# A change to a kernel

A Trainium2 kernel in raw Bass. Each change is traced through the code before it is run; then its result is given, and at the end why.

## The inputs

From the reference program:

~~~python
D_MODEL = 1024
BATCH = 1
SEQ = 256
DEPTH = 1
GRID_W = 64
CTX_LEN = 256
NORM_EPS = 1e-6
ROPE_BASE = 10000.0
MASK_VALUE = -1e30
DA_HEADS = 4
DA_HEAD_DIM = 64
Q_BLOCK = 128
WA_HEADS = 8
WA_KV_HEADS = 2
WA_GROUP = WA_HEADS // WA_KV_HEADS
WA_HEAD_DIM = 64
WINDOW = 128
BAND_BLOCK = WINDOW
QA_COLS = DA_HEADS * 2 * DA_HEAD_DIM
KA_COLS = DA_HEADS * 2 * DA_HEAD_DIM
VA_COLS = DA_HEADS * 2 * DA_HEAD_DIM
QB_COLS = WA_HEADS * WA_HEAD_DIM
KB_COLS = WA_KV_HEADS * WA_HEAD_DIM
VB_COLS = WA_KV_HEADS * WA_HEAD_DIM
IN_COLS = QA_COLS + KA_COLS + VA_COLS + QB_COLS + KB_COLS + VB_COLS
SPLIT_POINTS = [QA_COLS, QA_COLS + KA_COLS, QA_COLS + KA_COLS + VA_COLS,
                QA_COLS + KA_COLS + VA_COLS + QB_COLS,
                QA_COLS + KA_COLS + VA_COLS + QB_COLS + KB_COLS]
DA_OUT = DA_HEADS * 2 * DA_HEAD_DIM
WA_OUT = WA_HEADS * WA_HEAD_DIM
MIX_WIDTH = DA_OUT + WA_OUT
N_EXPERTS = 32
TOP_K = 4
D_EXPERT = 1024
SWIGLU_LIMIT = 7.0
MOBA_HEADS = 8
def setup_inputs(seed=0):
    out = dict(first_inputs(seed))
    for name, value in second_inputs(seed + 1).items():
        if name != "x":
            out[name + "_2"] = value
    return out
def setup_inputs(seed=0):
    import zlib
    import numpy as np
    out = dict(_drawn_inputs(seed))
    spreads = {}
    factors = {'norm1_g': 2.961,
     'lam_k1': 8.0,
     'lam_q2': 8.0,
     'sink': 64.0,
     'b_router': 3.815,
     'b_gate_up': 8.0,
     'b_down': 22.104,
     'norm_mem_2': 3.091,
     'ffn_conv_b_2': 3.446,
     'subln_g': 3.0,
     'swa_sinks_2': 4.478}
    for name, (base, spread) in spreads.items():
        noise = np.random.default_rng([zlib.crc32(name.encode()), seed]).standard_normal(out[name].shape)
        drawn = base * np.exp(spread * noise) if base else spread * noise
        out[name] = __import__('jax').numpy.asarray(drawn.astype(out[name].dtype))
    for name, factor in factors.items():
        out[name] = (out[name] * factor).astype(out[name].dtype)
    return out
~~~

## The kernel

This version passes the check below. Parts that the changes do not touch are left out, as marked.

~~~python
from contextlib import ExitStack
import numpy as np
import concourse.bass as bass
from concourse import mybir
F32 = mybir.dt.float32
I32 = mybir.dt.int32
U32 = mybir.dt.uint32
ALU = mybir.AluOpType
ACT = mybir.ActivationFunctionType
AX = mybir.AxisListType
P = 128
D = 1024
KC = D // P
T = 256
TT = T // P
GRID_W = 64
EPS = 1e-6
HD = 64
QK_SCALE = HD ** -0.5
MEM_SCALE = P ** -0.5
MASKED = -1e30
LAM_INIT = 0.2
N_EXPERTS = 32
TOP_K = 4
SLOTS = 64
ROUNDS_MORE = T // SLOTS - 1
D_EXPERT = 1024
FFN = 2816
FC = FFN // P
SWIGLU_LIMIT = 7.0
SWIGLU_ALPHA = 1.702
NUM_BUCKETS = 32
RING = 6
SLOT = 4096
UNITS_EXPERT = 6
SMALL = [("ident", 128), ("tri", 128), ("cos", T), ("sin", T), ("wmask", 2 * P), ("iota_slot", 128),
# ... lines 37 to 40 left out
SMALL_AT = {}
SMALL_N = 0
# ... lines 43 to 45 left out
AT_X = 0
AT_HX = 2048
AT_YT = 6144
AT_QA, AT_KA, AT_QB, AT_KB, AT_VA, AT_VB = 8192, 9216, 11264, 12288, 13312, 15360
AT_CS, AT_ROW = 15872, 16128
AT_SQ, AT_R, AT_SH, AT_T1 = 16384, 17408, 17920, 18432
AT_E, AT_MEM, AT_PT = 18944, 20992, 23040
AT_BUCKET, AT_BROW = 18944, 23552
AT_HX2, AT_HX2TM = 2048, 4096
AT_XG, AT_SGT, AT_S, AT_SG, AT_SEL = 6144, 7168, 7424, 7680, 7936
AT_KME, AT_VME, AT_BIAS, AT_BGU, AT_BDN = 8192, 9216, 10240, 13312, 15360
AT_G, AT_LIN, AT_SIGM, AT_U, AT_A, AT_AT, AT_Y = 16384, 16896, 17408, 17920, 18432, 18944, 19456
AT_PICK, AT_GT, AT_LAM = 19968, 20224, 23040
AT_SQ2 = 24320
AT_H, AT_QMB, AT_KMB = 2048, 6144, 7168
AT_VMB, AT_VSW, AT_KSW, AT_QSW, AT_QME = 13312, 14336, 14592, 15104, 16128
AT_S2, AT_E2, AT_P2, AT_PT2, AT_OMB = 17152, 18176, 19200, 20224, 21248
AT_OSW, AT_OME = 6144, 7168
AT_GMB, AT_GSW, AT_GME = 4096, 22272, 10240
AT_MERGED, AT_MIX, AT_SQ3 = 13312, 15360, 17408
AT_FT, AT_UB, AT_GELU, AT_SQ4 = 4096, 9728, 11776, 12288
ARENA = 25088
def build(nc, io, out):
    ctx = ExitStack()
    with ctx:
        def sb(name, shape, dt=F32):
            return ctx.enter_context(nc.sbuf_tensor(name, shape, dt))
        def sem(name):
            return ctx.enter_context(nc.semaphore(name))
        ring = sb("ring", [P, RING, SLOT])
        small = sb("small", [P, SMALL_N])
        arena = sb("arena", [P, ARENA])
# ... lines 78 to 105 left out
        ps = ctx.enter_context(nc.psum_tensor("ps", [P, 8, 512], F32))
        bias_rows = nc.dram_tensor("bias_rows", [16, 512], F32)
        def col(name):
            at, width = SMALL_AT[name]
            return small[:, at:at + width]
        def buf(at, *shape):
            n = 1
            for s in shape:
                n *= s
            v = arena[:, at:at + n]
            if len(shape) == 2:
                return v.rearrange("p (a b) -> p a b", a=shape[0])
            if len(shape) == 3:
                return v.rearrange("p (a b c) -> p a b c", a=shape[0], b=shape[1])
            return v
        def slot(u, a):
            return ring[:, u % RING, :].rearrange("p (a n) -> p a n", a=a)
# ... lines 123 to 149 left out
        h, k_me, v_me = buf(AT_H, KC, T), buf(AT_KME, 4, T), buf(AT_VME, TT, 512)
# ... lines 151 to 176 left out
        proj_mm, proj_dve, proj_act = sem("proj_mm"), sem("proj_dve"), sem("proj_act")
        sc_mm, max_set, exp_set, p_set = sem("sc_mm"), sem("max_set"), sem("exp_set"), sem("p_set")
# ... lines 179 to 191 left out
        kv_mm, kv_act = sem("kv_mm"), sem("kv_act")
# ... lines 193 to 200 left out
            def __init__(self, pre):
                self.gather_mm, self.x_ready = sem(pre + "gather_mm"), sem(pre + "x_ready")
                self.s_ready, self.sel_ready = sem(pre + "s_ready"), sem(pre + "sel_ready")
                self.sg_ready, self.h_free = sem(pre + "sg_ready"), sem(pre + "h_free")
                self.g_ready, self.sig_ready = sem(pre + "g_ready"), sem(pre + "sig_ready")
                self.u_ready, self.a_ready = sem(pre + "u_ready"), sem(pre + "a_ready")
                self.at_mm, self.at_ready = sem(pre + "at_mm"), sem(pre + "at_ready")
                self.sgt_mm, self.sgt_ready = sem(pre + "sgt_mm"), sem(pre + "sgt_ready")
                self.y_ready, self.round_done = sem(pre + "y_ready"), sem(pre + "round_done")
                self.shifted = sem(pre + "shifted")
        MAIN, MORE = MoeSems("m_"), MoeSems("f_")
        more_full = [sem(f"more_full{i}") for i in range(RING)]
        MAIN.units, MAIN.units0, MAIN.full, MAIN.full0 = moe_units, 0, slot_full, lambda u: filled(u)
        MORE.units, MORE.units0, MORE.full, MORE.full0 = more_units, 1, more_full, lambda u: 16
        def blocks(w, c0, width):
            return w.rearrange("(k p) n -> p k n", p=P)[:, :, c0:c0 + width]
        def rows(w, k0, nk):
            return w.rearrange("(k p) n -> p k n", p=P)[:, k0:k0 + nk, :]
        w_mod, w_in, w_out = io["w_mod"][0], io["w_in"][0], io["w_out"][0]
        w_in2, w_kv, w_out2 = io["w_in_2"][0], io["w_mem_kv_2"][0], io["w_out_2"][0]
        w_up, w_down2 = io["w_ffn_up_2"][0], io["w_ffn_down_2"][0]
        w_gu, w_dn = io["w_gate_up"][0], io["w_down"][0]
        first = [blocks(w_mod, 512 * u, 512) for u in range(4)]
        U_IN = len(first)
        first += [blocks(w_in, 512 * u, 512) for u in range(4)] + [blocks(w_in, 2048, 256)]
        U_MOD2 = len(first)
        first += [blocks(w_mod, 512 * u, 512) for u in range(4, 12)]
        U_OUT = len(first)
        first += [blocks(w_out, 512 * u, 512) for u in range(2)]
        U_KV = len(first)
        first += [blocks(w_kv, 512 * u, 512) for u in range(2)]
        U_MOE = len(first)
        U_C = U_MOE + UNITS_EXPERT * N_EXPERTS
        V_IN = U_C
        second = [blocks(w_in2, 512 * u, 512) for u in range(4)] + [blocks(w_in2, 2048, 256)]
        second += [blocks(w_in2, 2304 + 512 * u, 512) for u in range(7)]
        V_BR = U_C + len(second)
        second += [rows(io[n][0], 0, 4) for n in ("w_branch_moba_2", "w_branch_swa_2", "w_branch_mem_2")]
        V_OUT = U_C + len(second)
        second += [blocks(w_out2, 512 * u, 512) for u in range(2)]
        V_UP = U_C + len(second)
        second += [blocks(w_up, 512 * u, 512) for u in range(FC // 2)]
        V_DN = U_C + len(second)
        second += [rows(w_down2, 4 * u, min(4, FC - 4 * u)) for u in range((FC + 3) // 4)]
        def unit_dst(u, src):
            n = 1
            for s in src.shape[1:]:
                n *= s
            return ring[:, u % RING, 0:n].rearrange("p (k n) -> p k n", k=src.shape[1])
        def filled(u):
            return 16 * (u // RING + 1)
        JOBS = ([("qa", 0), ("qa", 1)] + [("ka", i) for i in range(4)] + [("va", i) for i in range(4)]
                + [("qb", 0), ("qb", 1), ("kb", 0), ("kb", 1), ("vb", 0)])
        ROPED = [i for i, (n, _) in enumerate(JOBS) if n[0] in "qk"]
        COPIED = [i for i, (n, _) in enumerate(JOBS) if n[0] in "kv"]
        EARLY = 10
        def upto(jobs, n):
            return sum(j <= n for j in jobs)
        N_DA, N_AT = 8, 16
        def step_a(a):
            return (a // 4, a % 4) if a < N_DA else ((a - N_DA) % 2, (a - N_DA) // 2)
        def p_upto(a):
            return a + 1 if a < N_DA else N_DA + 2 * (a - N_DA + 1)
        TURNS = []
# ... lines 265 to 268 left out
                    TURNS.append(("p", a - 1, 1))
            if a in (7, 11):
                TURNS.append(("y", a // 8, 0))
        def turn(kind, a, c=0):
            return TURNS.index((kind, a, c))
        ADA_STEP = 5
        def ada_at(a):
            return 4 + a - ADA_STEP if ADA_STEP <= a < ADA_STEP + 8 else None
        C_JOBS = ([("qmb", 0), ("qmb", 1), ("kmb", 0), ("kmb", 1),
                   ("vmb", 0), ("vmb", 1), ("qsw", 0), ("qsw", 1), ("ksw", 0), ("vsw", 0), ("qme", 0), ("qme", 1)]
                  + [("gate", i) for i in range(12)])
        C_EARLY, N_C = 6, 24
        def c_filler(a):
            return C_EARLY + a if a < 14 else (C_EARLY + a - 2 if 16 <= a < 20 else None)
        def step_c(a):
            kind, j, qt = a // 8, a % 8 // 2, a % 2
            return kind, j, qt, (T if kind == 2 else P * (qt + 1)), (1 if kind == 2 else 2)
        NORM1, NORM_MEM, NORM2, NORM_FINAL, NORM_PRE, NORM_POST, NORM_FFN, NORM_LAST = range(8)
        def chain(engine, done):
            count = [0]
            def link(ins):
                count[0] += 1
                ins.then_inc(done, 1)
                engine.wait_ge(done, count[0])
            return link
        block = ctx.enter_context(nc.Block())
        freed = [(ada_mm, n + 1) for n in range(4)]
        freed += [(proj_mm, 2), (proj_mm, 6), (proj_mm, 10), (proj_mm, 12), (proj_mm, 15)]
        freed += [(ada_mm, n + 1) for n in range(4, 12)] + [(out_mm, 2), (out_mm, 4)]
        freed += [(kv_mm, 2), (kv_mm, 4)]
        freed += [(moe_units, n + 1) for n in range(UNITS_EXPERT * N_EXPERTS)]
        freed += [(c_mm, 2 * n + 2) for n in range(12)]
        freed += [(br_mm, 4 * n + 4) for n in range(3)] + [(mix_mm, 2), (mix_mm, 4)]
        freed += [(up_mm, 2 * n + 2) for n in range(FC // 2)] + [(dn_mm, n + 1) for n in range((FC + 3) // 4)]
        @block.sync
        def _(sp):
            def load(u, dst, src):
                if u >= RING:
                    sp.wait_ge(*freed[u - RING])
                sp.dma_start(dst, src).then_inc(slot_full[u % RING], 16)
            gu_rows = w_gu.rearrange("e (k p) n -> e p k n", p=P)
            dn_rows = w_dn.rearrange("e (k p) n -> e p k n", p=P)
            def expert_unit(e, q):
                if q < 4:
                    return slot(U_MOE + q, 2), gu_rows[e, :, 2 * q:2 * q + 2, :]
                return slot(U_MOE + q, 4), dn_rows[e, :, 4 * (q - 4):4 * (q - 4) + 4, :]
# ... lines 315 to 341 left out
        def bias_loads(engine, group, landed):
            for qt in range(TT):
                keys, at = P * (qt + 1), P * qt
                for quad in range(4):
                    q_last = P * qt + 32 * quad + 31
                    src = bass.AP(bias_rows, 512 * 8 * group + T - 1 - q_last, [[1, 32], [512, 8], [1, keys]])
                    engine.dma_start(bias[32 * quad:32 * quad + 32, :, at:at + keys], src).then_inc(landed, 16)
        BIAS_LOADS = 4 * TT
        @block.gpsimd
        def _(pool):
            nc.gpsimd.memset(ones[:], 1.0).then_inc(ones_set, 1)
            nc.gpsimd.memset(cs, 0.0).then_inc(cs_zero, 1)
            pool.wait_ge(pv_mm, N_AT)
            nc.gpsimd.memset(b_gu, 0.0).then_inc(bgu_zero, 1)
            pool.wait_ge(c_max, 8)
            bias_loads(pool, 1, sw_bias_in)
        @block.tensor
        def _(pe):
            def mm(out_, lhsT, rhs, start, stop, **kw):
                return nc.tensor.matmul(out_, lhsT, rhs, start=start, stop=stop, **kw)
# ... lines 362 to 365 left out
            def sum_squares(norm, src, bank, width):
                for k in range(KC):
                    pe.wait_ge(sq_set, KC * norm + k + 1)
                    mm(ps[:, bank, 0:width], ones[:], src[:, k % 2, :], k == 0, k == KC - 1).then_inc(sq_used, 1)
# ... lines 370 to 372 left out
            def ada_rows(n, bank):
                u = n if n < 4 else U_MOD2 + n - 4
                w = slot(u, KC)
                pe.wait_ge(slot_full[u % RING], filled(u))
                if n:
                    pe.wait_ge(ada_row, n)
                for k in range(KC):
                    for j in range(4):
                        last = mm(ps[32 * j:32 * j + 32, bank, 0:P], cs[:, k, :], w[:, k, P * j:P * j + P],
                                  k == 0, k == KC - 1)
                last.then_inc(ada_mm, 1)
            def ada_turn(n, bank):
                pe.wait_ge(ada_row, n + 1)
                if n:
                    pe.wait_ge(ada_col, n)
                nc.tensor.transpose(ps[:, bank, 0:P], modrow[:, n % 2, :], ident).then_inc(ada_t, 1)
# ... lines 389 to 395 left out
            def project(n):
                name, i = JOBS[n]
                if n >= 2:
                    pe.wait_ge(proj_dve, upto(ROPED, n - 2))
                    if upto(COPIED, n - 2):
                        pe.wait_ge(proj_act, upto(COPIED, n - 2))
                bank = n % 2
                u = U_IN + {"qa": 0, "ka": 1, "va": 2, "qb": 3, "kb": 4, "vb": 4}[name]
                pe.wait_ge(slot_full[u % RING], filled(u))
                w = ring[:, u % RING, 0:2048].rearrange("p (k n) -> p k n", k=KC) if u == U_IN + 4 else slot(u, KC)
                def normed(k):
                    if n == 0:
                        pe.wait_ge(hx_x, k + 1)
                    if n == 2:
                        pe.wait_ge(hx_c, k + 1)
                if name in ("qa", "qb"):
                    for c in range(2):
                        m = 2 * i + c
                        for k in range(KC):
                            if c == 0:
                                normed(k)
                            last = mm(ps[:, bank, T * c:T * c + T], w[:, k, P * m:P * m + P], hx[:, k, 0:T],
                                      k == 0, k == KC - 1)
                elif name == "ka":
                    for k in range(KC):
                        normed(k)
                        last = mm(ps[:, bank, :], w[:, k, P * i:P * i + P], hx[:, k, :], k == 0, k == KC - 1)
                elif name == "kb":
                    for k in range(KC):
                        for half in range(2):
                            last = mm(ps[HD * half:HD * half + HD, bank, :], w[:, k, HD * i:HD * i + HD], hx[:, k, :],
                                      k == 0, k == KC - 1)
                elif name == "va":
                    for k in range(KC):
                        last = mm(ps[:, bank, :], hx[:, k, P * i:P * i + P], w[:, k, :], k == 0, k == KC - 1)
                else:
                    for t in range(4):
                        for k in range(KC):
                            last = mm(ps[:, bank, P * t:P * t + P], hx[:, k, P * t:P * t + P], w[:, k, P:2 * P],
                                      k == 0, k == KC - 1)
                last.then_inc(proj_mm, 1)
            for n in range(EARLY):
                project(n)
            def scores(a):
                qt, j = step_a(a)
                b = a % 2
                if a == 0:
                    pe.wait_ge(proj_dve, upto(ROPED, EARLY - 1))
                    pe.wait_ge(proj_act, upto(COPIED, EARLY - 1))
                    pe.wait_ge(ada_col, 4)
                    pe.wait_ge(ms_set, NORM_MEM + 1)
                if a == N_DA:
                    pe.wait_ge(proj_dve, len(ROPED))
                    pe.wait_ge(proj_act, len(COPIED))
                if a >= 2:
                    pe.wait_ge(exp_set, 2 * (a - 1))
                for c in range(2):
                    half = slice(HD * c, HD * c + HD)
                    q = (qa if a < N_DA else qb)[half, j, P * qt:P * qt + P]
                    k = ka[half, j, :] if a < N_DA else kb[half, j // 2, :]
                    last = mm(ps[:, 4 + 2 * b + c, :], q, k, True, True)
                last.then_inc(sc_mm, 1)
            def turn_bank(kind, a, c=0):
                n = turn(kind, a, c)
                if n:
                    pe.wait_ge(pt_set, n)
                src = y_da if kind == "y" else e_a[:, a % 2, c]
                if kind == "y":
                    pe.wait_ge(yda_set, a + 1)
                else:
                    pe.wait_ge(p_set, p_upto(a) if a < N_DA else p_upto(a - 1) + c + 1)
                for kt in range(4):
                    last = nc.tensor.transpose(ps[:, 2, P * kt:P * kt + P], src[:, P * kt:P * kt + P], ident)
                last.then_inc(pt_mm, 1)
            def values(a):
                qt, j = step_a(a)
                pe.wait_ge(pt_set, turn("p", a, int(a >= N_DA)) + 1)
                if a < N_DA:
                    if a == 4:
                        pe.wait_ge(ov_set, 1)
                    for kt in range(4):
                        last = mm(ps[:, 3, P * j:P * j + P], pT_a[a % 2][:, 0, kt, :], va[:, kt, P * j:P * j + P],
                                  kt == 0, kt == 3)
                else:
                    if a == N_DA:
                        pe.wait_ge(ov_set, 2)
                    else:
                        pe.wait_ge(pv_set, a - N_DA)
                    kv = j // 2
                    for kt in range(4):
                        for c in range(2):
                            last = mm(ps[HD * c:HD * c + HD, 3, 0:P], vb[:, kt, HD * kv:HD * kv + HD],
                                      pT_a[a % 2][:, c, kt, :], kt == 0, kt == 3)
                last.then_inc(pv_mm, 1)
            for a in range(N_AT + 2):
                if a < N_AT:
                    scores(a)
                if EARLY + a < len(JOBS):
                    project(EARLY + a)
                if ada_at(a) is not None:
                    if a == ADA_STEP:
                        pe.wait_ge(proj_dve, len(ROPED))
                        pe.wait_ge(proj_act, len(COPIED))
                    else:
                        ada_turn(ada_at(a) - 1, 0)
                    ada_rows(ada_at(a), 1)
                if a == ADA_STEP + 8:
                    ada_turn(11, 0)
                if 1 <= a <= N_AT:
                    turn_bank("p", a - 1)
                if a >= 2:
                    values(a - 2)
                if N_DA < a <= N_AT:
                    turn_bank("p", a - 1, 1)
                if a in (7, 11):
                    turn_bank("y", a // 8)
            def memory_job(n):
                u, i, bank = U_KV + n // 2, n % 2, 6 + n % 2
                w = slot(u, KC)
                if n == 0:
                    pe.wait_ge(exp_set, 2 * N_AT)
                    pe.wait_ge(mem_set, KC)
                if n >= 2:
                    pe.wait_ge(kv_act, n - 1)
                pe.wait_ge(slot_full[u % RING], filled(u))
                if n < 2:
                    for c in range(2):
                        m = 2 * i + c
                        for k in range(KC):
                            last = mm(ps[:, bank, T * c:T * c + T], w[:, k, P * m:P * m + P], memT[:, k, :],
                                      k == 0, k == KC - 1)
                else:
                    for k in range(KC):
                        last = mm(ps[:, bank, :], memT[:, k, P * i:P * i + P], w[:, k, :], k == 0, k == KC - 1)
                last.then_inc(kv_mm, 1)
            pe.wait_ge(ada_col, 12)
            pe.wait_ge(pt_set, len(TURNS))
            pe.wait_ge(pv_set, N_AT - N_DA)
            for n in range(4):
                u = U_OUT + n // 2
                w = slot(u, KC)
                pe.wait_ge(slot_full[u % RING], filled(u))
# ... lines 538 to 540 left out
                    m = 2 * (n % 2) + c
                    for k in range(KC):
                        last = mm(ps[:, n % 2, T * c:T * c + T], w[:, k, P * m:P * m + P], yT[:, k, :],
                                  k == 0, k == KC - 1)
                last.then_inc(out_mm, 1)
            sum_squares(NORM2, sq2, 2, T)
            memory_job(0)
            for t in range(TT):
                for k in range(KC):
                    if t == 0:
                        pe.wait_ge(hx2_set, k + 1)
                    last = mm(ps[:, 3, 32 * t:32 * t + 32], hx2[:, k, P * t:P * t + P],
                              col("w_router")[:, 32 * k:32 * k + 32], k == 0, k == KC - 1)
# ... lines 554 to 557 left out
                if n >= 2:
                    pe.wait_ge(tm_set, n - 1)
                for c in range(4):
                    last = nc.tensor.transpose(ps[:, n % 2, P * c:P * c + P], hx2[:, 4 * half + c, P * t:P * t + P],
                                               ident)
                last.then_inc(tm_mm, 1)
            memory_job(1)
            pe.wait_ge(route_set, 1)
            for t in range(TT):
                mm(ps[:, 4, 32 * t:32 * t + 32], col("tri"), chosen[:, t, :], True, t == 0)
                if t:
                    mm(ps[:, 4, 32 * t:32 * t + 32], ones[:], chosen[:, 0, :], False, True)
            for t in range(TT):
                last = mm(ps[:, 4, 64:96], ones[:], chosen[:, t, :], t == 0, t == TT - 1)
            last.then_inc(rank_mm, 1)
            for t in range(TT):
                last = nc.tensor.transpose(ps[0:32, 5, P * t:P * t + P], gates[:, t, 0:N_EXPERTS], ident)
            last.then_inc(gt_mm, 1)
            memory_job(2)
            memory_job(3)
            pe.wait_ge(gt_set, 1)
            pe.wait_ge(bdn_in, 16)
            pe.wait_ge(most_set, 1)
            pe.wait_ge(kv_act, 4)
            for m in range(KC):
                mm(ps[:, 4 + m // 2, T * (m % 2):T * (m % 2) + T], b_dn[0:N_EXPERTS, P * m:P * m + P], gates_t[:],
                   m % 2 == 0, False, skip_group_check=True)
            pe.wait_ge(ms_set, NORM2 + 1)
            pe.wait_ge(tm_set, 4)
            pe.wait_ge(log_set, 1)
            pe.wait_ge(bgu_in, 16)
            def round_pe(S, r):
                def gather(half):
                    for c in range(4):
                        for t in range(TT):
                            last = mm(ps[:, 2, P * c:P * c + P], hx2tm[:, t, P * (4 * half + c):P * (4 * half + c) + P],
                                      s_hot[:, t].rearrange("p a b -> p (a b)"), t == 0, t == TT - 1)
                    last.then_inc(S.gather_mm, 1)
                def combine():
                    for c in range(4):
                        for half in range(2):
                            m = 4 * half + c
                            rows_ = slice(SLOTS * half, SLOTS * half + SLOTS)
                            last = mm(ps[:, 4 + m // 2, T * (m % 2):T * (m % 2) + T], y_e[rows_, P * c:P * c + P],
                                      sgt[rows_, :], False, False, skip_group_check=True)
                    return last
# ... lines 604 to 665 left out
            def if_more(engine):
                engine.wait_ge(most_set, 1)
                return engine.If(engine.value_load(most_i[0:1, 0:1], min_val=0, max_val=T) > SLOTS)
# ... lines 669 to 673 left out
            C_UNIT = {"qmb": (V_IN, 0), "kmb": (V_IN + 1, 0), "vmb": (V_IN + 2, 0),
# ... lines 675 to 725 left out
            def turn_c(a):
                kind, j, qt, keys, heads = step_c(a)
                if a >= 1:
                    pe.wait_ge(c_pts, a)
                pe.wait_ge(c_p, a + 1)
                nk = keys // P
                for c in range(heads):
                    for kt in range(nk):
                        at = P * (nk * c + kt)
                        last = nc.tensor.transpose(ps[:, 2, at:at + P], p_c[:, a % 2, c, P * kt:P * kt + P], ident)
                last.then_inc(c_pt, 1)
# ... lines 737 to 825 left out
        def _(act):
            A = nc.scalar.activation
# ... lines 828 to 837 left out
            A(lamv[:, 2:4], lamv[:, 0:2], ACT.Exp).then_inc(lame_set, 1)
            def square(norm, k, dst, src):
                if k >= 2:
                    act.wait_ge(sq_used, KC * norm + k - 1)
                A(dst, src, ACT.Square).then_inc(sq_set, 1)
            def root(norm):
                act.wait_ge(ms_set, norm + 1)
                A(nrm[:, 1], nrm[:, 0], ACT.Sqrt).then_inc(root_set, 1)
# ... lines 846 to 853 left out
            A(rope1, shuf, ACT.Sqrt).then_inc(root_set, 1)
            def ada_copy(n, bank):
                act.wait_ge(ada_mm, n + 1)
                if n >= 2:
                    act.wait_ge(ada_t, n - 1)
                A(modrow[:, n % 2], ps[:, bank, 0:P], ACT.Copy).then_inc(ada_row, 1)
            for n in range(4):
                ada_copy(n, 5)
# ... lines 862 to 870 left out
            def copy_job(n):
                name, i = JOBS[n]
                if n not in COPIED:
                    return
                act.wait_ge(proj_mm, n + 1)
                if name in ("ka", "kb"):
                    dst = ka if name == "ka" else kb
                    act.wait_ge(proj_dve, upto(ROPED, n))
                    A(dst[:, i, T:2 * T], ps[:, n % 2, T:2 * T], ACT.Copy).then_inc(proj_act, 1)
                elif name == "va":
                    A(va[:, i], ps[:, n % 2, :], ACT.Copy).then_inc(proj_act, 1)
                else:
                    A(vb, ps[:, n % 2, :].rearrange("p (a b) -> p a b", a=4), ACT.Copy).then_inc(proj_act, 1)
            for n in range(EARLY):
                copy_job(n)
            act.wait_ge(subln_set, 1)
            act.wait_ge(bias_out, 16)
            def copy_turn(kind, s, c=0):
                act.wait_ge(pt_mm, turn(kind, s, c) + 1)
                src = ps[:, 2, :].rearrange("p (a b) -> p a b", a=4)
                if kind == "y":
                    A(yT[:, 0:4, P * s:P * s + P], src, ACT.Copy, scale=subln_s[:, 0:1]).then_inc(pt_set, 1)
                else:
                    if s >= 2:
                        act.wait_ge(pv_mm, s - 1)
                    A(pT_a[s % 2][:, c], src, ACT.Copy).then_inc(pt_set, 1)
            for a in range(N_AT + 2):
                if a < N_AT:
                    b, j = a % 2, step_a(a)[1]
                    act.wait_ge(max_set, a + 1)
                    if a >= 2:
                        act.wait_ge(pt_mm, turn("p", a - 2, int(a - 2 >= N_DA)) + 1)
                    for c in range(2):
                        A(e_a[:, b, c], ps[:, 4 + 2 * b + c, :], ACT.Exp, bias=negm[:, b, c:c + 1], scale=QK_SCALE,
                          accum_out=esum[:, b, c:c + 1]).then_inc(exp_set, 1)
                    if a >= N_DA:
                        for c in range(2):
                            A(esink[:, b, c:c + 1], col("sink")[:, 2 * j + c:2 * j + c + 1], ACT.Exp,
                              bias=negm[:, b, c:c + 1]).then_inc(sinkexp_set, 1)
                if a in (6, 10):
                    act.wait_ge(oms_set, a // 6 if a == 6 else 2)
                    A(oss[:], oss[:], ACT.Sqrt).then_inc(oroot_set, 1)
                if EARLY + a < len(JOBS):
                    copy_job(EARLY + a)
                if ada_at(a) is not None:
                    ada_copy(ada_at(a), 1)
                if 1 <= a <= N_AT:
                    copy_turn("p", a - 1)
                if a - 2 in (3, 7):
                    act.wait_ge(pv_mm, a - 1)
                    if a - 2 == 7:
                        act.wait_ge(pt_mm, turn("y", 0) + 1)
                    A(y_da, ps[:, 3, :], ACT.Copy).then_inc(ov_set, 1)
                    act.wait_ge(ov_set, (a - 2) // 4 + 1)
                    A(o_sq, y_da, ACT.Square).then_inc(osq_set, 1)
                if a - 2 >= N_DA:
                    qt, j = step_a(a - 2)
                    act.wait_ge(pv_mm, a - 1)
                    A(yT[:, 4 + j, P * qt:P * qt + P], ps[:, 3, 0:P], ACT.Copy).then_inc(pv_set, 1)
                if N_DA < a <= N_AT:
                    copy_turn("p", a - 1, 1)
                if a in (7, 11):
                    copy_turn("y", a // 8)
            act.wait_ge(pv_mm, N_AT)
            act.dma_start(b_dn[0:N_EXPERTS], io["b_down"][0]).then_inc(bdn_in, 16)
            act.wait_ge(bias_out, 16)
            bias_loads(act, 0, bias_in)
            for k in range(KC):
                act.wait_ge(x1_set, k + 1)
                square(NORM2, k, sq2[:, k % 2], xT[:, k])
            root(NORM2)
            def copy_memory(n):
                act.wait_ge(kv_mm, n + 1)
                dst = k_me[:, 2 * n:2 * n + 2] if n < 2 else v_me[:, n - 2]
                src = ps[:, 6 + n % 2, :]
                A(dst, src.rearrange("p (a b) -> p a b", a=2) if n < 2 else src, ACT.Copy).then_inc(kv_act, 1)
            for k in range(KC):
                act.wait_ge(hx2_pre, k + 1)
                A(hx2[:, k], hx2[:, k], ACT.Identity, bias=modcol[:, 24 + k, 0:1]).then_inc(hx2_set, 1)
            act.wait_ge(bgu_zero, 1)
            act.dma_start(b_gu[0:N_EXPERTS], io["b_gate_up"][0]).then_inc(bgu_in, 16)
            for n in range(4):
                act.wait_ge(tm_mm, n + 1)
                A(hx2tm[:, n // 2, 512 * (n % 2):512 * (n % 2) + 512], ps[:, n % 2, :], ACT.Copy).then_inc(tm_set, 1)
            act.wait_ge(top_set, 1)
            for t in range(TT):
                A(top_e[:, t], top_v[:, t, 0:TOP_K], ACT.Exp, bias=top_n[:, t:t + 1],
                  accum_out=top_s[:, t:t + 1]).then_inc(tope_set, 1)
            copy_memory(0)
            act.wait_ge(gt_mm, 1)
            A(gates_t[:], ps[0:N_EXPERTS, 5, 0:T], ACT.Copy).then_inc(gt_set, 1)
            copy_memory(1)
            copy_memory(2)
            copy_memory(3)
            def round_act(S, r):
                A(y_e, small[:, SMALL_AT["cos"][0]:SMALL_AT["cos"][0] + 512], ACT.Copy, scale=0.0).then_inc(S.y_ready, 1)
                A(sgt, cos, ACT.Copy, scale=0.0).then_inc(S.sgt_ready, 1)
                def copy_gather(half, n):
                    act.wait_ge(S.gather_mm, n)
                    A(xg[:, 4 * half:4 * half + 4, :], ps[:, 2, :].rearrange("p (a b) -> p a b", a=4),
                      ACT.Copy).then_inc(S.x_ready, 1)
                for half in range(2):
                    copy_gather(half, r * 34 + (half + 1))
                with act.Fori(0, N_EXPERTS // 2) as i:
                    for j in range(2):
                        e = i * 2 + j
                        act.wait_ge(S.g_ready, r * 32 + (e + 1))
                        A(sig_e, g_e, ACT.Sigmoid, scale=SWIGLU_ALPHA).then_inc(S.sig_ready, 1)
                        act.wait_ge(S.sgt_mm, r * 32 + (e + 1))
                        A(sgt, ps[:, 3, 0:T], ACT.Copy).then_inc(S.sgt_ready, 1)
                        if j == 1:
                            for half in range(2):
                                copy_gather(half, r * 34 + (i * 2 + (half + 3)))
                        act.wait_ge(S.at_mm, r * 32 + (e + 1))
                        A(aT_e, ps[:, 2, :].rearrange("p (a b) -> p a b", a=4), ACT.Copy).then_inc(S.at_ready, 1)
                        act.wait_ge(S.units, (r * N_EXPERTS + e) * UNITS_EXPERT + (UNITS_EXPERT + S.units0))
                        A(y_e, ps[:, 3, :], ACT.Copy).then_inc(S.y_ready, 1)
                act.wait_ge(S.round_done, r + 1)
            round_act(MAIN, 0)
# ... lines 990 to 993 left out
            def copy_c(n):
# ... lines 995 to 1005 left out
                else:
                    to = {"qmb": q_mb, "kmb": k_mb, "qsw": q_sw, "ksw": k_sw, "qme": q_me}[name]
                    dst, src = to[:, 2 * i:2 * i + 2], pair
                A(dst, src, ACT.Copy).then_inc(c_act, 1)
            for k in range(KC):
                act.wait_ge(x2_pre, k + 1)
# ... lines 1012 to 1082 left out
        def _(dve):
            V = nc.vector
# ... lines 1085 to 1108 left out
            def inverse_rms(norm, bank):
                dve.wait_ge(sq_used, KC * (norm + 1))
                V.tensor_scalar(nrm[:, 0], ps[:, bank, 0:T], 1.0 / D, EPS, ALU.mult, ALU.add).then_inc(ms_set, 1)
                dve.wait_ge(root_set, norm + 1)
                link(V.reciprocal(rinv, nrm[:, 1]))
            def times(dst, src, g):
                return V.scalar_tensor_tensor(dst, src, g, rinv, ALU.mult, ALU.mult)
            def ada_columns(n, bank):
                dve.wait_ge(ada_t, n + 1)
                src = ps[:, bank, 0:P].rearrange("p (j v) -> p j v", j=4)[:, :, 0:2]
                b_mod = col("b_mod")[:, 4 * n:4 * n + 4].unsqueeze(2).to_broadcast([P, 4, 2])
                V.tensor_tensor(modcol[:, 4 * n:4 * n + 4, :], src, b_mod, ALU.add).then_inc(ada_col, 1)
# ... lines 1121 to 1135 left out
            def rope(n):
                if n not in ROPED:
                    return
                name, i = JOBS[n]
                dve.wait_ge(proj_mm, n + 1)
                if name in ("qa", "qb"):
                    w, dst = 2 * T, (qa if name == "qa" else qb)[:, 2 * i:2 * i + 2]
                else:
                    w, dst = T, (ka if name == "ka" else kb)[:, i:i + 1, 0:T]
                nt = w // T
                def wide(x):
                    return x.rearrange("p (a b) -> p a b", a=nt)
                if n:
                    dve.wait_ge(proj_dve, upto(ROPED, n - 1))
                V.tensor_tensor(wide(rope1[:, 0:w]), wide(ps[:, n % 2, 0:w]),
                                cos.unsqueeze(1).to_broadcast([P, nt, T]), ALU.mult)
                link(V.stream_shuffle(shuf[:, 0:w], ps[:, n % 2, 0:w], swap16))
                link(V.tensor_tensor(wide(shuf[:, 0:w]), wide(shuf[:, 0:w]),
                                     sin.unsqueeze(1).to_broadcast([P, nt, T]), ALU.mult))
                V.tensor_tensor(dst, wide(rope1[:, 0:w]), wide(shuf[:, 0:w]), ALU.add).then_inc(proj_dve, 1)
            for n in range(EARLY):
                rope(n)
            def maxima(a):
# ... lines 1159 to 1167 left out
                if a < N_DA:
                    V.tensor_scalar(negm[:, b], mx[:, b], -QK_SCALE, None, ALU.mult).then_inc(max_set, 1)
                else:
                    link(V.scalar_tensor_tensor(mx[:, b], mx[:, b], QK_SCALE, col("sink")[:, 2 * j:2 * j + 2], ALU.mult,
                                                ALU.max))
                    V.tensor_scalar(negm[:, b], mx[:, b], -1.0, None, ALU.mult).then_inc(max_set, 1)
            def normalise(s):
                b = s % 2
                dve.wait_ge(exp_set, 2 * (s + 1))
                if s < N_DA:
                    link(V.reciprocal(rsum[:, b], esum[:, b]))
                    link(V.tensor_tensor(fneg[:], rsum[:, b, 1:2], neg_lam, ALU.mult))
                    link(V.tensor_scalar(e_a[:, b, 1], e_a[:, b, 1], fneg[:, 0:1], None, ALU.mult))
                    V.scalar_tensor_tensor(e_a[:, b, 0], e_a[:, b, 0], rsum[:, b, 0:1], e_a[:, b, 1], ALU.mult,
                                           ALU.add).then_inc(p_set, 1)
                else:
                    dve.wait_ge(sinkexp_set, 2 * (s - N_DA + 1))
                    link(V.tensor_tensor(tot[:], esum[:, b], esink[:, b], ALU.add))
                    link(V.reciprocal(rsum[:, b], tot[:]))
                    for c in range(2):
                        V.tensor_scalar(e_a[:, b, c], e_a[:, b, c], rsum[:, b, c:c + 1], None,
                                        ALU.mult).then_inc(p_set, 1)
            for a in range(N_AT + 1):
                if a < N_AT:
                    maxima(a)
                if a >= 1:
                    normalise(a - 1)
                if EARLY + a < len(JOBS):
                    rope(EARLY + a)
                if ada_at(a) is not None and a > ADA_STEP:
                    ada_columns(ada_at(a) - 1, 0)
                if a == ADA_STEP + 8:
                    ada_columns(11, 0)
                heads = lambda x: x.rearrange("p (a b) -> p a b", a=4)
                if a in (5, 9):
                    dve.wait_ge(osq_set, a // 4)
                    link(V.tensor_reduce(oss[:], heads(o_sq), AX.X, ALU.add))
                    V.tensor_scalar(oss[:], oss[:], 1.0 / P, EPS, ALU.mult, ALU.add).then_inc(oms_set, 1)
                if a in (6, 10):
# ... lines 1207 to 1225 left out
            link(last)
            V.tensor_scalar(top_n[:], top_v[:, :, 0], -1.0, None, ALU.mult).then_inc(top_set, 1)
            for t in range(TT):
                last = V.max_index(top_i[:, t], top_v[:, t], logits[:, t])
# ... lines 1230 to 1258 left out
                def one_hots(e0):
                    for t in range(TT):
                        for jj in range(2):
                            last = V.tensor_scalar(s_hot[:, t, jj], col("iota_slot")[:, 0:SLOTS],
                                                   rank[:, t, bass.ds(e0 + jj, 1)], None, ALU.is_equal)
                    last.then_inc(S.s_ready, 1)
                def selector(e):
                    V.tensor_copy(esel, ident[:, bass.ds(e, 1)].to_broadcast([P, SLOTS])).then_inc(S.sel_ready, 1)
                def gated(e, also=None):
                    for t in range(TT):
                        last = V.tensor_scalar(sg_hot[:, t], col("iota_slot"), rank[:, t, bass.ds(e, 1)],
                                               gates[:, t, bass.ds(e, 1)], ALU.is_equal, ALU.mult)
                        if t == 0 and also is not None:
                            last.then_inc(also, 1)
                    last.then_inc(S.sg_ready, 1)
# ... lines 1274 to 1305 left out
            def before_experts():
                dve.wait_ge(bias_in, 16 * BIAS_LOADS)
                flat = arena[:, AT_BIAS:AT_BIAS + 8 * 384]
                link(V.stream_shuffle(flat, flat, reverse32))
# ... lines 1310 to 1385 left out
            def product(n):
                dve.wait_ge(gelu_set, n + 1)
                dve.wait_ge(conv_set, 2 * n + 2)
                V.tensor_tensor(fT[:, 2 * n:2 * n + 2], gelu, u_val[n % 2], ALU.mult).then_inc(f_set, 1)
# ... lines 1390 to 1415 left out
def chunks_first(v):
    return np.asarray(v).reshape(-1, P).T
def features_first(x):
    return np.ascontiguousarray(np.asarray(x)[0].T.reshape(KC, P, T).transpose(1, 0, 2))
def everywhere(v):
    return np.broadcast_to(np.asarray(v).reshape(1, -1), (P, np.asarray(v).size))
# ... lines 1422 to 1446 left out
_BIG = ["w_mod", "w_in", "w_out", "w_gate_up", "w_down", "b_gate_up", "b_down", "w_in_2", "w_mem_kv_2",
        "w_branch_moba_2", "w_branch_swa_2", "w_branch_mem_2", "w_out_2", "w_ffn_up_2", "w_ffn_down_2"]
def kernel(**inputs):
# ... lines 1450 to 1454 left out
    for name, src in (("b_mod", "b_mod"), ("norm1_g", "norm1_g"), ("norm2_g", "norm2_g"), ("final_g", "final_g"),
                      ("mix_pre", "norm_mix_pre_2"), ("mix_post", "norm_mix_post_2"), ("ffn_pre", "norm_ffn_pre_2"),
                      ("ffn_post", "norm_ffn_post_2"), ("mem_g", "norm_mem_2"), ("subln", "subln_g"),
                      ("conv_w", "ffn_conv_w_2"), ("conv_b", "ffn_conv_b_2")):
# ... lines 1459 to 1462 left out
    for name, src in (("sink", "sink"), ("swa_sink", "swa_sinks_2"), ("b_router", "b_router")):
# ... lines 1464 to 1476 left out
    for n, a in arrays.items():
        a = np.ascontiguousarray(a)
        feeds["in_" + n] = a
        io[n] = nc.dram_tensor("in_" + n, a.shape, mybir.dt.from_np(a.dtype), kind="ExternalInput").ap()
    out = nc.dram_tensor("out_0", (P, KC, T), F32, kind="ExternalOutput").ap()
# ... lines 1482 to 1485 left out
~~~

## The check

Each version is built for the chip and then run in the instruction-level simulator with its race detector on. The run must end, and the outputs must be finite and agree with the reference within bounds. A version can fail by a data race, a semaphore race, a deadlock, NaN or inf, wrong values, a read of memory that it has not written, or a refusal by the build. The simulator fills memory that was never written with NaN and refuses most reads of bytes that still belong to an earlier tile.

## Change 1, to the kernel above

~~~diff
--- before.py
+++ after.py
@@ -223,12 +223,12 @@
         first = [blocks(w_mod, 512 * u, 512) for u in range(4)]
         U_IN = len(first)
         first += [blocks(w_in, 512 * u, 512) for u in range(4)] + [blocks(w_in, 2048, 256)]
+        U_KV = len(first)
+        first += [blocks(w_kv, 512 * u, 512) for u in range(2)]
         U_MOD2 = len(first)
         first += [blocks(w_mod, 512 * u, 512) for u in range(4, 12)]
         U_OUT = len(first)
         first += [blocks(w_out, 512 * u, 512) for u in range(2)]
-        U_KV = len(first)
-        first += [blocks(w_kv, 512 * u, 512) for u in range(2)]
         U_MOE = len(first)
         U_C = U_MOE + UNITS_EXPERT * N_EXPERTS
         V_IN = U_C
@@ -272,8 +272,12 @@
         def turn(kind, a, c=0):
             return TURNS.index((kind, a, c))
         ADA_STEP = 5
+        KV_STEP = len(JOBS) - EARLY
+        ADA_STEP = KV_STEP + 4
+        def kv_at(a):
+            return a - KV_STEP if KV_STEP <= a < ADA_STEP else None
         def ada_at(a):
-            return 4 + a - ADA_STEP if ADA_STEP <= a < ADA_STEP + 8 else None
+            return 4 + 2 * (a - ADA_STEP) if ADA_STEP <= a < ADA_STEP + 4 else None
         C_JOBS = ([("qmb", 0), ("qmb", 1), ("kmb", 0), ("kmb", 1),
                    ("vmb", 0), ("vmb", 1), ("qsw", 0), ("qsw", 1), ("ksw", 0), ("vsw", 0), ("qme", 0), ("qme", 1)]
                   + [("gate", i) for i in range(12)])
@@ -294,8 +298,8 @@
         block = ctx.enter_context(nc.Block())
         freed = [(ada_mm, n + 1) for n in range(4)]
         freed += [(proj_mm, 2), (proj_mm, 6), (proj_mm, 10), (proj_mm, 12), (proj_mm, 15)]
+        freed += [(kv_mm, 2), (kv_mm, 4)]
         freed += [(ada_mm, n + 1) for n in range(4, 12)] + [(out_mm, 2), (out_mm, 4)]
-        freed += [(kv_mm, 2), (kv_mm, 4)]
         freed += [(moe_units, n + 1) for n in range(UNITS_EXPERT * N_EXPERTS)]
         freed += [(c_mm, 2 * n + 2) for n in range(12)]
         freed += [(br_mm, 4 * n + 4) for n in range(3)] + [(mix_mm, 2), (mix_mm, 4)]
@@ -487,34 +491,13 @@
                             last = mm(ps[HD * c:HD * c + HD, 3, 0:P], vb[:, kt, HD * kv:HD * kv + HD],
                                       pT_a[a % 2][:, c, kt, :], kt == 0, kt == 3)
                 last.then_inc(pv_mm, 1)
-            for a in range(N_AT + 2):
-                if a < N_AT:
-                    scores(a)
-                if EARLY + a < len(JOBS):
-                    project(EARLY + a)
-                if ada_at(a) is not None:
-                    if a == ADA_STEP:
-                        pe.wait_ge(proj_dve, len(ROPED))
-                        pe.wait_ge(proj_act, len(COPIED))
-                    else:
-                        ada_turn(ada_at(a) - 1, 0)
-                    ada_rows(ada_at(a), 1)
-                if a == ADA_STEP + 8:
-                    ada_turn(11, 0)
-                if 1 <= a <= N_AT:
-                    turn_bank("p", a - 1)
-                if a >= 2:
-                    values(a - 2)
-                if N_DA < a <= N_AT:
-                    turn_bank("p", a - 1, 1)
-                if a in (7, 11):
-                    turn_bank("y", a // 8)
             def memory_job(n):
-                u, i, bank = U_KV + n // 2, n % 2, 6 + n % 2
+                u, i, bank = U_KV + n // 2, n % 2, n % 2
                 w = slot(u, KC)
                 if n == 0:
-                    pe.wait_ge(exp_set, 2 * N_AT)
                     pe.wait_ge(mem_set, KC)
+                    pe.wait_ge(proj_dve, len(ROPED))
+                    pe.wait_ge(proj_act, len(COPIED))
                 if n >= 2:
                     pe.wait_ge(kv_act, n - 1)
                 pe.wait_ge(slot_full[u % RING], filled(u))
@@ -528,6 +511,31 @@
                     for k in range(KC):
                         last = mm(ps[:, bank, :], memT[:, k, P * i:P * i + P], w[:, k, :], k == 0, k == KC - 1)
                 last.then_inc(kv_mm, 1)
+            for a in range(N_AT + 2):
+                if a < N_AT:
+                    scores(a)
+                if EARLY + a < len(JOBS):
+                    project(EARLY + a)
+                if kv_at(a) is not None:
+                    memory_job(kv_at(a))
+                unit = ada_at(a)
+                if unit is not None:
+                    if a == ADA_STEP:
+                        pe.wait_ge(kv_act, 4)
+                    ada_rows(unit, 1)
+                if 1 <= a <= N_AT:
+                    turn_bank("p", a - 1)
+                if unit is not None:
+                    ada_turn(unit, 0)
+                    ada_rows(unit + 1, 1)
+                if a >= 2:
+                    values(a - 2)
+                if N_DA < a <= N_AT:
+                    turn_bank("p", a - 1, 1)
+                if unit is not None:
+                    ada_turn(unit + 1, 0)
+                if a in (7, 11):
+                    turn_bank("y", a // 8)
             pe.wait_ge(ada_col, 12)
             pe.wait_ge(pt_set, len(TURNS))
             pe.wait_ge(pv_set, N_AT - N_DA)
@@ -544,7 +552,6 @@
                                   k == 0, k == KC - 1)
                 last.then_inc(out_mm, 1)
             sum_squares(NORM2, sq2, 2, T)
-            memory_job(0)
             for t in range(TT):
                 for k in range(KC):
                     if t == 0:
@@ -561,7 +568,6 @@
                     last = nc.tensor.transpose(ps[:, n % 2, P * c:P * c + P], hx2[:, 4 * half + c, P * t:P * t + P],
                                                ident)
                 last.then_inc(tm_mm, 1)
-            memory_job(1)
             pe.wait_ge(route_set, 1)
             for t in range(TT):
                 mm(ps[:, 4, 32 * t:32 * t + 32], col("tri"), chosen[:, t, :], True, t == 0)
@@ -573,12 +579,9 @@
             for t in range(TT):
                 last = nc.tensor.transpose(ps[0:32, 5, P * t:P * t + P], gates[:, t, 0:N_EXPERTS], ident)
             last.then_inc(gt_mm, 1)
-            memory_job(2)
-            memory_job(3)
             pe.wait_ge(gt_set, 1)
             pe.wait_ge(bdn_in, 16)
             pe.wait_ge(most_set, 1)
-            pe.wait_ge(kv_act, 4)
             for m in range(KC):
                 mm(ps[:, 4 + m // 2, T * (m % 2):T * (m % 2) + T], b_dn[0:N_EXPERTS, P * m:P * m + P], gates_t[:],
                    m % 2 == 0, False, skip_group_check=True)
@@ -894,6 +897,11 @@
                     if s >= 2:
                         act.wait_ge(pv_mm, s - 1)
                     A(pT_a[s % 2][:, c], src, ACT.Copy).then_inc(pt_set, 1)
+            def copy_memory(n):
+                act.wait_ge(kv_mm, n + 1)
+                dst = k_me[:, 2 * n:2 * n + 2] if n < 2 else v_me[:, n - 2]
+                src = ps[:, n % 2, :]
+                A(dst, src.rearrange("p (a b) -> p a b", a=2) if n < 2 else src, ACT.Copy).then_inc(kv_act, 1)
             for a in range(N_AT + 2):
                 if a < N_AT:
                     b, j = a % 2, step_a(a)[1]
@@ -912,10 +920,14 @@
                     A(oss[:], oss[:], ACT.Sqrt).then_inc(oroot_set, 1)
                 if EARLY + a < len(JOBS):
                     copy_job(EARLY + a)
+                if kv_at(a) is not None:
+                    copy_memory(kv_at(a))
                 if ada_at(a) is not None:
                     ada_copy(ada_at(a), 1)
                 if 1 <= a <= N_AT:
                     copy_turn("p", a - 1)
+                if ada_at(a) is not None:
+                    ada_copy(ada_at(a) + 1, 1)
                 if a - 2 in (3, 7):
                     act.wait_ge(pv_mm, a - 1)
                     if a - 2 == 7:
@@ -939,11 +951,6 @@
                 act.wait_ge(x1_set, k + 1)
                 square(NORM2, k, sq2[:, k % 2], xT[:, k])
             root(NORM2)
-            def copy_memory(n):
-                act.wait_ge(kv_mm, n + 1)
-                dst = k_me[:, 2 * n:2 * n + 2] if n < 2 else v_me[:, n - 2]
-                src = ps[:, 6 + n % 2, :]
-                A(dst, src.rearrange("p (a b) -> p a b", a=2) if n < 2 else src, ACT.Copy).then_inc(kv_act, 1)
             for k in range(KC):
                 act.wait_ge(hx2_pre, k + 1)
                 A(hx2[:, k], hx2[:, k], ACT.Identity, bias=modcol[:, 24 + k, 0:1]).then_inc(hx2_set, 1)
@@ -956,12 +963,8 @@
             for t in range(TT):
                 A(top_e[:, t], top_v[:, t, 0:TOP_K], ACT.Exp, bias=top_n[:, t:t + 1],
                   accum_out=top_s[:, t:t + 1]).then_inc(tope_set, 1)
-            copy_memory(0)
             act.wait_ge(gt_mm, 1)
             A(gates_t[:], ps[0:N_EXPERTS, 5, 0:T], ACT.Copy).then_inc(gt_set, 1)
-            copy_memory(1)
-            copy_memory(2)
-            copy_memory(3)
             def round_act(S, r):
                 A(y_e, small[:, SMALL_AT["cos"][0]:SMALL_AT["cos"][0] + 512], ACT.Copy, scale=0.0).then_inc(S.y_ready, 1)
                 A(sgt, cos, ACT.Copy, scale=0.0).then_inc(S.sgt_ready, 1)
@@ -1194,10 +1197,9 @@
                     normalise(a - 1)
                 if EARLY + a < len(JOBS):
                     rope(EARLY + a)
-                if ada_at(a) is not None and a > ADA_STEP:
-                    ada_columns(ada_at(a) - 1, 0)
-                if a == ADA_STEP + 8:
-                    ada_columns(11, 0)
+                if ada_at(a) is not None:
+                    ada_columns(ada_at(a), 0)
+                    ada_columns(ada_at(a) + 1, 0)
                 heads = lambda x: x.rearrange("p (a b) -> p a b", a=4)
                 if a in (5, 9):
                     dve.wait_ge(osq_set, a // 4)
~~~

### Trace

1. The hunks in order.
 - `U_KV`: units 9 and 10 are now the `w_kv` blocks. `U_MOD2` moves from 9 to 11, `U_OUT` to 19, and `U_MOE` stays 21.
 - Steps: `KV_STEP = len(JOBS) - EARLY`, `ADA_STEP = KV_STEP + 4`, a new `kv_at`, and `ada_at` now gives two units per step.
 - `freed`: the two `kv_mm` entries move ahead of the `ada_mm` ones.
 - PE: `memory_job` is moved into the attention loop with banks 0/1 in place of 6/7. Its `exp_set` wait goes and waits on `proj_dve` and `proj_act` come. The ada rows and turns are rearranged. The four late calls and the late `kv_act` wait go.
 - ACT: `copy_memory` is moved up, reads bank `n % 2`, and writes `k_me` and `v_me` during attention. A second `ada_copy` is added per step.
 - DVE: two `ada_columns` calls per step.

2. Step numbers. `JOBS` has 2 + 4 + 4 + 2 + 2 + 1 = 15 entries, so `KV_STEP` = 5 and `ADA_STEP` = 9. `kv_at` gives jobs 0, 1, 2, 3 at a = 5, 6, 7, 8. `ada_at` gives 4, 6, 8, 10 at a = 9 to 12, so with `unit + 1` rows 4 to 11 are all made once.

3. Ring order: does each unit's release match? In `freed`, entries 0..3 are ada, 4..8 proj, 9..10 kv, 11..18 ada, 19..20 out, as in `first`. Unit 9 waits `freed[3]`, (ada_mm, 4). Unit 10 waits `freed[4]`, (proj_mm, 2). Unit 15 waits `freed[9]`, (kv_mm, 2), met at a = 6. Unit 16 waits (kv_mm, 4), met at a = 8. Unit 17 waits `freed[11]`, (ada_mm, 5), met at a = 9. Ada row n uses unit 11 + n - 4, so rows 8 and 9 take units 15 and 16, whose releases come earlier. `filled(u)` follows the unit number. No cycle here.

4. Banks 0 and 1: is there a collision with projections or ada? `project(14)` runs at a = 4 in bank 0. `memory_job(0)` waits `proj_dve` for all of `ROPED` and `proj_act` for all of `COPIED`, and those readers are finished by their a = 4 iterations. Job n >= 2 waits `kv_act` n - 1, so the bank has been read out. `ada_rows(4, 1)` at a = 9 follows `pe.wait_ge(kv_act, 4)`, which also frees bank 0 for `ada_turn`. This closes.

5. Can the new ada order block? At a = 9, `ada_rows(4)` needs `ada_row` 4, already set. ACT copies it after `ada_mm` 5, and `ada_turn(4, 0)` then needs `ada_row` 5 and `ada_col` 4. `ada_rows(5)` needs `ada_row` 5. ACT runs `copy_turn("p", 8)` and then `ada_copy(5)`, with `ada_mm` 6 and `ada_t` 4. PE runs `values(7)` and the second p turn, whose `p_set` comes from `normalise(8)`, earlier on DVE. `ada_turn(5, 0)` needs `ada_row` 6 and `ada_col` 5, and DVE sets the latter in the first `ada_columns`. DVE's second waits `ada_t` 6. ACT's a = 10 wait for `oms_set` 2 is met later in DVE's a = 9. At a = 12, `ada_turn(11, 0)` needs `ada_row` 12 and `ada_col` 11, supplied in the same way. The chain moves.

6. The modrow halves: `ada_copy(5)` writes half 1, last used by row 3 and transposed by `ada_t` 4. `ada_turn(n)` waits `ada_col` n before overwriting bank 0. These close.

7. Inputs of the moved job: `memT` is guarded by `mem_set >= KC`. The printed offsets give `AT_MEM` = 20992 to 23040, clear of `AT_E` (18944 to 20992) and of `AT_PT` = 23040. Closed by those constants.

8. Destinations of the moved copies. `k_me` is `buf(AT_KME, 4, T)`, columns 8192 to 9216. `v_me` is `buf(AT_VME, TT, 512)`, columns 9216 to 10240. `AT_QA` is 8192 and `AT_KA` is 9216. From `qa[half, j, P * qt:P * qt + P]`, four rows of T occupy 8192 to 9216. `ka` holds four rows of 512 from 9216 to 11264. So `k_me[:, m]` is exactly `qa[:, m]`, and `v_me[:, t]` is exactly `ka[:, t]`. Are those rows dead when the copies run?

9. Reads of `qa` and `ka`: for a < 8, `step_a(a)` = (a // 4, a % 4). Row 0 is last read by `scores(4)`, row 1 by `scores(5)`, row 2 by `scores(6)`, row 3 by `scores(7)`.
 - `copy_memory(0)` at a = 5 writes `qa` rows 0 and 1. It waits `kv_mm` 1, and `memory_job(0)` follows `scores(5)` on PE. The Trainium skill's TensorE page says matmuls start and complete in program order, so both rows are dead.
 - `copy_memory(2)` and `copy_memory(3)` write `ka` rows 0 and 1 after `kv_mm` 3 and 4, which lie after `scores(7)` and `scores(8)`. Dead too.
 - `copy_memory(1)` at a = 6 writes `k_me[:, 2:4]`, columns 8704 to 9216, `qa` rows 2 and 3. It waits only `kv_mm` 2, incremented by `memory_job(1)` at PE a = 6. `scores(6)` is before that increment, but `scores(7)` is after it. `scores(7)` reads `qa[half, 3, 128:256]`, columns 9088 to 9216, inside the write.

10. Does another wait order the write after `scores(7)`? ACT at a = 6, before the copy, waits `max_set` 7 (from `maxima(6)`), `pt_mm` for the turn of step 4, and `oms_set` 1. `oms_set` 1 comes from DVE a = 5. The body of `maxima` is left out, but DVE reaches `maxima(7)` only in its next iteration. None of the printed waits needs `sc_mm` 8. EARLY + 6 is 16, so no `copy_job` stands between.

11. Does anything order the write before the read? `scores(7)` waits `exp_set` 12, the exps of steps 0 to 5. PE's turn at a = 6 waits `pt_set` 5 and `p_set` 6. `values(4)` waits `pt_set` 5 and `ov_set` 1, both given in ACT's a = 5. `copy_memory(1)` comes after the exps of step 6 and before `copy_turn("p", 5)`, so none of these cover it. The read and the write are unordered both ways, whichever comes first in time. If the write wins, `scores(7)` multiplies memory keys in place of queries as well.

12. Remaining place: `memory_job` was formerly called after the whole attention loop, and that place was what kept the copies behind every score. The replacement waits concern only the projections. Engine and operand legality is unchanged: ScalarE copies fp32 PSUM to SBUF, and each output stays within one bank.

13. Ring, banks 0/1, and ada order close. The fault is `copy_memory(1)` writing `qa` row 3 while `scores(7)` reads it with no ordering semaphore. The missing order holds on every schedule, so the race detector should be the first to report; wrong scores for head 3, second query tile, would be the later symptom. The forecast is a data race in SBUF.

Verdict before the run: it fails with a data race (chance of passing: 4 in 100).

### Result

The version failed with a data race.

~~~text
RaceCondition: Single-core race (core 0)
WRITE(arena) without proper synchronization with prior op READ(arena) which is PE instruction #433, but this WRITE is only synchronized with PE instructions through #424.
Prior Instruction I-883 :  PE Matmult wait:S[exp_set]>=12 out=[dt.float32@ps_set+3072:[[4096, 128], [1, 512]]] in=[dt.float32@arena_set+10752:[[25088, 64], [1, 512]], dt.float32@arena_set+9088:[[25088, 64], [1, 128]]] start_tensor_calc=True stop_tensor_calc=True tile_size=(64, 128) tile_position=(0, 0) 
Current Instruction I-3872 : ACT Activation wait:S[kv_mm]>=2 out=[dt.float32@arena_set+8704:[[25088, 128], [1, 512]]] in=[dt.float32@ps_set+512:[[4096, 128], [1, 512]], 0, 1, 0] func=ActivationFunctionType.Copy  update:S[kv_act]++1
~~~

## Trying a fix

Step 9 found this: I-883 is the c = 0 matmul of `scores(7)`, reading `qa` row 3 at 9088. I-3872 is `copy_memory(1)`, writing from 8704 after only `kv_mm` 2. The copy needs `sc_mm` 8; the other three copies already follow their readers.

~~~diff
--- before.py
+++ after.py
@@ -900,4 +900,6 @@
             def copy_memory(n):
                 act.wait_ge(kv_mm, n + 1)
+                if n == 1:
+                    act.wait_ge(sc_mm, N_DA)
                 dst = k_me[:, 2 * n:2 * n + 2] if n < 2 else v_me[:, n - 2]
                 src = ps[:, n % 2, :]
~~~

`sc_mm` 8 comes after both matmuls of `scores(7)`, the last reader of `qa`. PE gets there on `exp_set` 12, `pt_set` 5, `p_set` 6 and `ov_set` 1, none of which needs the waiting copy, so no cycle forms. The ninth increment follows the eighth on PE, so the count does not race. The remaining risk is a second fault in left-out lines or the rearranged ada steps; the traced orders make a pass likely. Chance of passing: 88 in 100.

The patched version passed the check.

The run confirms that the copy now follows `scores(7)` without a deadlock; the patched version was not run on a chip. The patch cures the fault: `sc_mm` 8 counts the last read of the shared columns. It keeps every moved job and gives up the overlap of `copy_memory(1)`, and of the ScalarE work queued behind it, with `scores(7)`.

## Why change 1 failed

The deciding rule comes from code and message: an arena reuse needs a wait covering its last reader when that reader is on another engine. `kv_mm` 2 proves only PE work up to `memory_job(1)`, and the last read of the shared columns is one iteration later. Before the change, the calls of `memory_job` stood after the attention loop on PE, and that put all memory jobs, and so the copies, after every score. The overview page of the Trainium skill calls unsynced concurrent access to the same memory a real hazard, so on a chip `scores(7)` may read memory keys in place of queries; neither version was run on a chip.

The trace in hindsight. Right, and by the real cause. Steps 8 to 11 decided it, and they hold. Step 10 left the body of `maxima` open; the message settles it, since it finds the write synchronized with the PE only through an instruction before the read. Step 12 correctly names the former place after the attention loop as the lost protection. The closed steps on ring order, banks 0 and 1 and the ada turns fit the pass of the patched version, which keeps all those lines. No second fault was named, and none showed.

To carry over. When work is moved earlier in a kernel with hand-assigned arena offsets, compute the columns its outputs share with buffers still in use, and check that each write into them is ordered after the last access to those columns, by its own wait, by an explicit drain where the access is on the same engine, or through a chain of waits, including accesses one iteration later on another engine.
